# A change to a kernel

A Trainium2 kernel in Tile for eight cores. Each change is traced through the code before it is run; then its result is given, and at the end why.

## The inputs

From the reference program:

~~~python
D_MODEL = 1024
BATCH = 1
SEQ = 512
DEPTH = 1
N_ATTN_HEADS = 8
HEAD_DIM = 64
ATTN_WIDTH = N_ATTN_HEADS * HEAD_DIM
MOBA_BLOCK = 256
MOBA_TOPK = 3
MOBA_Q_BLOCK = 64
N_SGU_GROUPS = 8
SGU_GROUP_DIM = 64
SGU_WIDTH = N_SGU_GROUPS * SGU_GROUP_DIM
SGU_CHUNK = 128
D_FF = 2816
CONV_WIDTH = 3
N_MOD = 6
EPS = 1e-6
IN_WIDTH = 3 * ATTN_WIDTH + 2 * SGU_WIDTH + 2 * D_MODEL
kernel_name = 'hybrid_moba_gmlp_convffn_adaln'
_drawn_inputs = setup_float32
def setup_float32(seed: int = 0) -> dict:
    key = jax.random.key(0)
    ks = jax.random.split(key, 18)
    def nrm(k, shape, scale):
        return jax.random.normal(k, shape, jnp.float32) * scale
    L = DEPTH
    return {
        'x': nrm(ks[0], (BATCH, SEQ, D_MODEL), 1.0),
        'c': nrm(ks[1], (BATCH, D_MODEL), 1.0),
        'w_mod': nrm(ks[2], (L, D_MODEL, N_MOD * D_MODEL), 0.5 * D_MODEL ** -0.5),
        'b_mod': nrm(ks[3], (L, N_MOD * D_MODEL), 0.02),
        'g_mix': 1.0 + nrm(ks[4], (L, D_MODEL), 0.05),
        'w_in': nrm(ks[5], (L, D_MODEL, IN_WIDTH), D_MODEL ** -0.5),
        'g_sgu': 1.0 + nrm(ks[6], (L, SGU_WIDTH), 0.05),
        'w_sgu_s': nrm(ks[7], (L, N_SGU_GROUPS, SGU_CHUNK, SGU_CHUNK), SGU_CHUNK ** -0.5),
        'b_sgu_s': 1.0 + nrm(ks[8], (L, N_SGU_GROUPS, SGU_CHUNK), 0.1),
        'w_attn_br': nrm(ks[9], (L, ATTN_WIDTH, D_MODEL), ATTN_WIDTH ** -0.5),
        'w_sgu_br': nrm(ks[10], (L, SGU_WIDTH, D_MODEL), SGU_WIDTH ** -0.5),
        'w_out': nrm(ks[11], (L, D_MODEL, D_MODEL), D_MODEL ** -0.5),
        'g_ffn': 1.0 + nrm(ks[12], (L, D_MODEL), 0.05),
        'w_up': nrm(ks[13], (L, D_MODEL, 2 * D_FF), D_MODEL ** -0.5),
        'w_conv': nrm(ks[14], (L, CONV_WIDTH, 2 * D_FF), CONV_WIDTH ** -0.5),
        'b_conv': nrm(ks[15], (L, 2 * D_FF), 0.02),
        'w_down': nrm(ks[16], (L, D_FF, D_MODEL), D_FF ** -0.5),
        'g_final': 1.0 + nrm(ks[17], (D_MODEL,), 0.05),
    }
def setup_float32(seed=0):
    import zlib
    import numpy as np
    out = dict(_drawn_inputs(seed))
    spreads = {}
    factors = {'b_mod': 2.904,
     'g_mix': 6.102,
     'g_sgu': 8.0,
     'b_sgu_s': 5.113,
     'g_ffn': 4.069,
     'b_conv': 8.0}
    for name, (base, spread) in spreads.items():
        noise = np.random.default_rng([zlib.crc32(name.encode()), seed]).standard_normal(out[name].shape)
        drawn = base * np.exp(spread * noise) if base else spread * noise
        out[name] = jnp.asarray(drawn.astype(out[name].dtype))
    for name, factor in factors.items():
        out[name] = (out[name] * factor).astype(out[name].dtype)
    return out
def setup_inputs():
    return {k: jnp.asarray(v).astype(jnp.bfloat16) for k, v in setup_float32(0).items()}
~~~

## The kernel

This version passes the check below.

~~~python
import concourse.bass as bass
from concourse.libnrt import PhysicalAddress, get_dma_mask_from_physical, logical_to_physical_core_id
from concourse import mybir
BF = mybir.dt.bfloat16
F32 = mybir.dt.float32
ACT = mybir.ActivationFunctionType
ALU = mybir.AluOpType
AX = mybir.AxisListType
SEQ8 = ("core_a", "core_b", "hbm")
EPS = 1e-6
NEG = -1e30
SYNC = mybir.DependencyInfo(mybir.DependencyClass.Sync, mybir.DependencyReason.DATA)
BLK = [(0, 128), (128, 128), (256, 96)]
def input_shard_spec():
    return {
        "x": (None, SEQ8, None),
        "c": (None, SEQ8),
        "w_mod": (None, SEQ8, None),
        "w_down": (None, SEQ8, None),
        "g_sgu": (None, SEQ8),
        "w_sgu_s": (None, SEQ8, None, None),
        "b_sgu_s": (None, SEQ8, None),
    }
def kernel(tc, ins, outs):
    nc = tc.nc
    V, S, G, T, P = nc.vector, nc.scalar, nc.gpsimd, nc.tensor, nc.sync
    x, c, w_mod, b_mod, g_mix = ins["x"], ins["c"], ins["w_mod"], ins["b_mod"], ins["g_mix"]
    w_in, g_sgu, w_sgu, b_sgu = ins["w_in"], ins["g_sgu"], ins["w_sgu_s"], ins["b_sgu_s"]
    w_ab, w_sb, w_out, g_ffn = ins["w_attn_br"], ins["w_sgu_br"], ins["w_out"], ins["g_ffn"]
    w_up, w_conv, b_conv, w_down, g_fin = ins["w_up"], ins["w_conv"], ins["b_conv"], ins["w_down"], ins["g_final"]
    out = outs[0]
    from contextlib import ExitStack
    es = ExitStack()
    cp = es.enter_context(tc.sbuf_pool(name="cp", bufs=1))
    psp = es.enter_context(tc.psum_pool(name="psp", bufs=8))
    def sb(shape, dt, name):
        return cp.tile(shape, dt, name=name)
    def ps(dt=F32, name="mm"):
        return psp.tile([128, 512 if dt == F32 else 1024], dt, name=name, tag="mm")
    E = mybir.EngineType
    es.enter_context(tc.manual_schedule(engines={E.PE, E.Activation, E.DVE, E.SP, E.Pool}))
    def gate(load, inst):
        tc.add_manual_dep(load.ins, inst.ins.name, SYNC, reason="keep the DMA queues free for the exchange")
        return load
    c_sb = sb([128, 1], BF, "c_sb")
    x_sb = sb([64, 1024], BF, "x_sb")
    wmod = sb([128, 6144], BF, "wmod")
    vec_sb = sb([48, 128], BF, "vec_sb")
    gmx_sb = sb([8, 128], BF, "gmx_sb")
    gff_sb = sb([8, 128], BF, "gff_sb")
    win = sb([128, 8, 576], BF, "win")
    P.dma_start(out=x_sb[:], in_=x[0, :, :])
    S.dma_start(out=c_sb[:], in_=c[0, :].rearrange("(p o) -> p o", o=1))
    S.preload_act_table(ACT.Gelu_apprx_tanh)
    P.dma_start(out=wmod[:, 0:2048], in_=w_mod[0, :, 0:2048])
    S.dma_start(out=vec_sb[:], in_=b_mod[0, :].rearrange("(j p) -> j p", p=128))
    pid = nc.sync.partition_id()
    def load_win(dst, col, n):
        return P.dma_start(out=win[:, :, dst:dst + n],
                           in_=w_in[0, :, bass.ds(pid * n + col, n)].rearrange("(c p) n -> p c n", p=128))
    load_win(0, 0, 64)
    load_win(64, 512, 64)
    P.dma_start(out=gmx_sb[:], in_=g_mix[0, :].rearrange("(j p) -> j p", p=128))
    idf = sb([128, 128], F32, "idf")
    idb = sb([128, 128], BF, "idb")
    ones = sb([128, 128], BF, "ones")
    zer = sb([128, 512], BF, "zer")
    mskN = sb([128, 128], BF, "mskN")
    mskT = sb([128, 128], BF, "mskT")
    mhalf = sb([128, 4], F32, "mhalf")
    epsT = sb([128, 1], F32, "epsT")
    qT = sb([128, 512], BF, "qT"); kT = sb([128, 512], BF, "kT")
    vaug = sb([128, 4, 65], BF, "vaug")
    m16 = sb([128, 16], F32, "m16")
    esel = sb([128, 4, 64], BF, "esel")
    pair = sb([128, 128], F32, "pair")
    G.memset(idf[:], 0.0)
    G.affine_select(out=idf[:], in_=idf[:], compare_op=ALU.not_equal, fill=1.0, base=0, pattern=[[-1, 128]], channel_multiplier=1)
    V.memset(zer[:], 0.0)
    V.memset(ones[:], 1.0)
    V.memset(mhalf[:], -0.5)
    V.memset(epsT[:], EPS)
    V.memset(qT[64:128, :], 0.0)
    V.memset(kT[64:128, :], 0.0)
    V.memset(vaug[:], 1.0)
    V.memset(esel[:], 0.0)
    G.memset(mskN[:], 0.0)
    G.affine_select(out=mskN[:], in_=mskN[:], compare_op=ALU.is_ge, fill=NEG, base=0, pattern=[[-1, 128]], channel_multiplier=1)
    G.memset(mskT[:], 0.0)
    G.affine_select(out=mskT[:], in_=mskT[:], compare_op=ALU.is_ge, fill=NEG, base=0, pattern=[[1, 128]], channel_multiplier=-1)
    def warm(n):
        pwm = ps()
        for _ in range(n):
            T.matmul(pwm[:], lhsT=zer[:, 0:128], rhs=zer[:], start=True, stop=True, skip_group_check=True)
    modA_s = sb([128, 16], F32, "modA_s"); modA_d = sb([128, 8, 16], F32, "modA_d")
    modB_s = sb([128, 24], F32, "modB_s"); modB_d = sb([128, 8, 24], F32, "modB_d")
    modC_s = sb([128, 8], F32, "modC_s"); modC_d = sb([128, 8, 8], F32, "modC_d")
    xn_s = [sb([128, 256], BF, f"xn_s{i}") for i in range(2)]
    xn_d = [sb([128, 8, 256], BF, f"xn_d{i}") for i in range(2)]
    ss_s = sb([128, 4], F32, "ss_s"); ss_d = sb([128, 8, 4], F32, "ss_d")
    gt_s = sb([128, 2, 512], BF, "gt_s"); gt_d = sb([128, 8, 2, 64], BF, "gt_d")
    at_s = sb([128, 512], BF, "at_s"); at_d = sb([128, 8, 64], BF, "at_d")
    h2_s = [sb([128, 256], BF, f"h2_s{i}") for i in range(2)]
    h2_d = [sb([128, 8, 256], BF, f"h2_d{i}") for i in range(2)]
    y_s = [sb([128, 1024], BF, f"y_s{i}") for i in range(4)]
    y_d = [sb([128, 1024], BF, f"y_d{i}") for i in range(4)]
    o_s = sb([128, 512], BF, "o_s"); o_d = sb([128, 8, 512], BF, "o_d")
    cc = es.enter_context(tc.collective(
        replica_groups=[list(range(8))], sems=15,
        shared_outs=[t[:] for t in (modA_d, modB_d, modC_d, *xn_d, ss_d, gt_d, at_d, *h2_d, *y_d, o_d)]))
    nsem = [0]
    def gather(d, s):
        sem = cc.sems[nsem[0]]; nsem[0] += 1
        inc = cc.remote_dma_broadcast_einops(d, s, remote_sem=sem, repeat="R p f -> S p R f")
        cc.wait_inc(sem, inc, acquire=[d])
    def a2a(d, s, pat="R p (S s) -> S p R s"):
        sem = cc.sems[nsem[0]]; nsem[0] += 1
        inc = cc.remote_dma_broadcast_einops(d, s, remote_sem=sem, rearrange=pat)
        cc.wait_inc(sem, inc, acquire=[d])
    warm(5)
    sqx = sb([64, 1024], BF, "sqx"); ssx = sb([64, 2], F32, "ssx"); rsx = sb([64, 1], F32, "rsx")
    tnh = sb([128, 1], F32, "tnh"); chalf = sb([128, 1], F32, "chalf"); cact = sb([128, 1], BF, "cact")
    V.tensor_scalar(chalf[:], c_sb[:], 0.5, None, ALU.mult)
    S.activation(tnh[:], c_sb[:], ACT.Tanh, scale=0.5)
    V.scalar_tensor_tensor(sqx[:, 512:1024], x_sb[:, 512:1024], 1.0, x_sb[:, 512:1024], ALU.mult, ALU.mult, accum_out=ssx[:, 1:2])
    S.activation(sqx[:, 0:512], x_sb[:, 0:512], ACT.Square, accum_out=ssx[:, 0:1])
    V.scalar_tensor_tensor(cact[:], tnh[:], 1.0, chalf[:], ALU.add, ALU.mult)
    ssq = sb([64, 1], F32, "ssq")
    V.tensor_tensor(ssq[:], ssx[:, 0:1], ssx[:, 1:2], ALU.add)
    V.tensor_scalar(ssq[:], ssq[:], 1.0 / 1024, EPS, ALU.mult, ALU.add)
    V.tensor_copy(idb[:], idf[:])
    G.tensor_tensor(rsx[:], ssq[:], mhalf[0:64, 0:1], ALU.pow)
    xn = sb([64, 1024], BF, "xn")
    def mod_mm(j0, n):
        pm = ps()
        for j in range(n):
            T.matmul(pm[:, j:j + 1], lhsT=wmod[:, (j0 + j) * 128:(j0 + j + 1) * 128], rhs=cact[:],
                     start=(j == 0), stop=True, skip_group_check=True)
        return pm
    vec = sb([128, 56], F32, "vec")
    b8 = sb([128, 48], F32, "b8")
    vt = ps(BF)
    T.transpose(vt[:, 0:48], vec_sb[:], idb[0:48, 0:48])
    pmA = mod_mm(0, 16)
    pt = [ps(BF) for _ in range(2)]
    for h in range(2):
        V.tensor_scalar(xn[:, 512 * h:512 * h + 512], x_sb[:, 512 * h:512 * h + 512], rsx[:], None, ALU.mult)
        for k in range(4):
            kk = 4 * h + k
            T.transpose(pt[h][:, k * 64:k * 64 + 64], xn[:, kk * 128:kk * 128 + 128], idb[0:64, 0:64])
    S.activation(vec[:, 0:48], vt[:, 0:48], ACT.Copy)
    V.tensor_copy(xn_s[0][:], pt[0][:, 0:256])
    last_xn = S.activation(xn_s[1][:], pt[1][:, 0:256], ACT.Copy)
    V.tensor_scalar(b8[:], vec[:, 0:48], 0.125, None, ALU.mult)
    V.tensor_tensor(modA_s[:], pmA[:, 0:16], b8[:, 0:16], ALU.add)
    gather(xn_d[0][:], xn_s[0][:])
    gather(modA_d[:], modA_s[:])
    gather(xn_d[1][:], xn_s[1][:])
    mA = sb([128, 16], F32, "mA")
    mB = sb([128, 24], F32, "mB")
    mC = sb([128, 8], F32, "mC")
    wbr = sb([128, 8, 1024], BF, "wbr")
    wo = sb([128, 8, 1024], BF, "wo")
    def load_wbr(i, q):
        p0, w = ((0, w_ab), (64, w_sb))[i]
        return P.dma_start(out=wbr[p0:p0 + 64, :, 512 * q:512 * q + 512],
                           in_=w[0, :, 512 * q:512 * q + 512].rearrange("(r p) n -> p r n", p=64))
    gate(load_win(128, 2048, 64), last_xn)
    load_win(192, 1536, 64)
    load_win(256, 1024, 64)
    load_win(320, 2560, 256)
    wsg = sb([128, 128], BF, "wsg")
    bsg = sb([128, 1], BF, "bsg")
    gsg = sb([128, 64], BF, "gsg")
    P.dma_start(out=wsg[:], in_=w_sgu[0, 0, :, :])
    P.dma_start(out=bsg[:], in_=b_sgu[0, 0, :].rearrange("(p o) -> p o", o=1))
    P.dma_start(out=gsg[:], in_=g_sgu[0:1, :].broadcast_to([128, 64]))
    P.dma_start(out=gff_sb[:], in_=g_ffn[0, :].rearrange("(j p) -> j p", p=128))
    load_wbr(0, 0)
    pt2 = ps(BF)
    for k in range(8):
        T.transpose(pt2[:, k * 64:k * 64 + 64], x_sb[:, k * 128:k * 128 + 128], idb[0:64, 0:64])
    pg1 = ps(BF)
    T.transpose(pg1[:, 0:8], gmx_sb[:], idb[0:8, 0:8])
    V.tensor_copy(vec[:, 48:56], pg1[:, 0:8])
    xT = sb([128, 8, 64], F32, "xT")
    S.activation(xT[:].rearrange("p a b -> p (a b)"), pt2[:, 0:512], ACT.Copy)
    V.tensor_reduce(m16[:], idb[:].rearrange("p (r i) -> p i r", i=16), AX.X, ALU.add)
    V.tensor_tensor(pair[:, 0:64], idf[:, 0:64], idf[:, 64:128], ALU.add)
    V.tensor_copy(pair[:, 64:128], pair[:, 0:64])
    for t in range(4):
        V.tensor_copy(esel[:, t, 16 * t:16 * t + 16], m16[:])
    V.tensor_reduce(mA[:], modA_d[:].rearrange("p r f -> p f r"), AX.X, ALU.add)
    A1 = sb([128, 8], F32, "A1")
    V.scalar_tensor_tensor(A1[:], mA[:, 8:16], 1.0, vec[:, 48:56], ALU.add, ALU.mult)
    hT = sb([128, 8, 512], BF, "hT")
    for k in range(8):
        xnv = xn_d[k // 4][:].rearrange("p r (c s) -> p c r s", c=4)[:, k % 4]
        hk = hT[:, k].rearrange("p (r s) -> p r s", r=8)
        if k in (2, 5, 7):
            S.activation(hk, xnv, ACT.Identity, scale=A1[:, k:k + 1], bias=mA[:, k:k + 1])
        else:
            V.tensor_scalar(hk, xnv, A1[:, k:k + 1], mA[:, k:k + 1], ALU.mult, ALU.add)
    warm(5)
    pq = ps(); pk = ps()
    for i, k in enumerate((0, 1, 2, 3, 4, 6, 5, 7)):
        T.matmul(pq[0:64, :], lhsT=win[:, k, 0:64], rhs=hT[:, k], start=(i == 0), stop=(i == 7))
        T.matmul(pk[64:128, :], lhsT=win[:, k, 64:128], rhs=hT[:, k], start=(i == 0), stop=(i == 7))
    S.activation(qT[0:64, :], pq[0:64, :], ACT.Copy, scale=0.125)
    V.tensor_copy(kT[0:64, :], pk[64:128, :])
    def nat(p, t, w, c0, n, st):
        for k in range(8):
            T.matmul(p[:, w:w + n], lhsT=hT[:, k, t * 128:t * 128 + 128], rhs=win[:, k, c0:c0 + n],
                     start=(k == 0 and st), stop=(k == 7), skip_group_check=True)
    gvu = sb([128, 4, 128], F32, "gvu")
    sqv = sb([128, 4, 64], F32, "sqv")
    negm = sb([128, 4], F32, "negm")
    dg = sb([128, 512], BF, "dg")
    pS = {}
    for i in (3, 2, 1, 0):
        pS[i] = ps()
        n = (i + 1) * 128
        T.matmul(pS[i][:, 0:n], lhsT=qT[:, i * 128:n], rhs=kT[:, 0:n], start=True, stop=False, skip_group_check=True)
        T.matmul(pS[i][:, i * 128:n], lhsT=idb[:], rhs=mskN[:], start=False, stop=True, skip_group_check=True)
    for i in (3, 2, 1, 0):
        V.tensor_reduce(negm[:, i:i + 1], pS[i][:, 0:(i + 1) * 128], AX.X, ALU.max, negate=True)
    pv = [ps() for _ in range(2)]
    for t in range(4):
        nat(pv[t // 2], t, (t % 2) * 128, 128, 128, t % 2 == 0)
    for i in (3, 2):
        S.activation(dg[:, i * 128:i * 128 + 128], idb[:], ACT.Copy, scale=negm[:, i:i + 1])
    S.activation(gvu[:, 0:2], pv[0][:, 0:256].rearrange("p (t n) -> p t n", t=2), ACT.Gelu_apprx_tanh)
    for i in (1, 0):
        S.activation(dg[:, i * 128:i * 128 + 128], idb[:], ACT.Copy, scale=negm[:, i:i + 1])
    S.activation(gvu[:, 2:4], pv[1][:, 0:256].rearrange("p (t n) -> p t n", t=2), ACT.Gelu_apprx_tanh)
    S.preload_act_table(ACT.Exp)
    for t in range(4):
        last_ss = V.scalar_tensor_tensor(sqv[:, t], gvu[:, t, 0:64], 1.0, gvu[:, t, 0:64], ALU.mult, ALU.mult, accum_out=ss_s[:, t:t + 1])
    gather(ss_d[:], ss_s[:])
    PT = sb([128, 4, 512], BF, "PT")
    for kt in (3, 2, 1, 0):
        o = kt * 128
        pT = ps()
        T.matmul(pT[:, o:512], lhsT=kT[:, o:o + 128], rhs=qT[:, o:512], start=True, stop=False, skip_group_check=True)
        T.matmul(pT[:, o:512], lhsT=ones[:], rhs=dg[:, o:512], start=False, stop=False, skip_group_check=True)
        T.matmul(pT[:, o:o + 128], lhsT=idb[:], rhs=mskT[:], start=False, stop=True, skip_group_check=True)
        S.activation(PT[:, kt, o:512], pT[:, o:512], ACT.Exp)
    pvv = ps()
    for t in range(4):
        nat(pvv, t, t * 64, 256, 64, t == 0)
    V.tensor_copy(vaug[:, :, 0:64], pvv[:, 0:256].rearrange("p (t n) -> p t n", t=4))
    wsgT = sb([128, 128], BF, "wsgT")
    gff = sb([128, 8], F32, "gff")
    pw = ps(BF)
    T.transpose(pw[:, 0:128], wsg[:], idb[:])
    T.transpose(pw[:, 128:136], gff_sb[:], idb[0:8, 0:8])
    V.tensor_copy(wsgT[:], pw[:, 0:128])
    V.tensor_copy(gff[:], pw[:, 128:136])
    G.affine_select(out=wsgT[:], in_=wsgT[:], compare_op=ALU.is_ge, fill=0.0, base=0, pattern=[[1, 128]], channel_multiplier=-1)
    pg = [ps() for _ in range(2)]
    def gate_mm(g, ks):
        for k in ks:
            T.matmul(pg[g][:], lhsT=win[:, k, 320 + 128 * g:448 + 128 * g], rhs=hT[:, k], start=(k == 0), stop=(k == 7))
    gate_mm(0, range(8))
    S.activation(gt_s[:, 0], pg[0][:], ACT.Tanh, scale=0.5)
    gate(load_wbr(1, 0), last_ss)
    load_wbr(0, 1)
    comb = sb([128, 4, 128], BF, "comb")
    po = ps()
    for i in range(4):
        for kt in range(i + 1):
            T.matmul(po[:, i * 65:i * 65 + 65], lhsT=PT[:, kt, i * 128:i * 128 + 128], rhs=vaug[:, kt],
                     start=(i == 0 and kt == 0), stop=(kt == i), skip_group_check=True)
    pov = po[:, 0:260].rearrange("p (t n) -> p t n", t=4)
    rec = sb([128, 4, 1], F32, "rec")
    ssr = sb([128, 4], F32, "ssr"); rsv = sb([128, 4], F32, "rsv")
    V.tensor_reduce(ssr[:], ss_d[:].rearrange("p r f -> p f r"), AX.X, ALU.add)
    V.tensor_scalar(ssr[:], ssr[:], 1.0 / 512, EPS, ALU.mult, ALU.add)
    G.tensor_tensor(rsv[:], ssr[:], mhalf[:], ALU.pow)
    vsn = sb([128, 4, 64], BF, "vsn")
    for t in range(4):
        V.scalar_tensor_tensor(vsn[:, t], gvu[:, t, 0:64], rsv[:, t:t + 1], gsg[:], ALU.mult, ALU.mult)
    pmx = ps()
    T.matmul(pmx[:, 0:256], lhsT=wsgT[:], rhs=vsn[:].rearrange("p t n -> p (t n)"), start=True, stop=True)
    V.reciprocal(rec[:], pov[:, :, 64:65])
    last_cmb = V.tensor_tensor(comb[:, :, 0:64], pov[:, :, 0:64], rec[:].broadcast_to([128, 4, 64]), ALU.mult)
    V.scalar_tensor_tensor(comb[:, :, 64:128], pmx[:, 0:256].rearrange("p (t n) -> p t n", t=4), bsg[:], gvu[:, :, 64:128], ALU.add, ALU.mult)
    gate_mm(1, range(4))
    psg = ps(BF)
    for t in range(4):
        T.transpose(psg[:, t * 128:t * 128 + 128], comb[:, t], idb[:])
    V.tensor_scalar(at_s[:], psg[:, 0:512], 0.5, None, ALU.mult)
    a2a(at_d[:], at_s[:])
    gate_mm(1, range(4, 8))
    S.activation(gt_s[:, 1], pg[1][:], ACT.Tanh, scale=0.5)
    S.preload_act_table(ACT.Abs_reciprocal_sqrt)
    a2a(gt_d[:], gt_s[:], "R p g (S s) -> S p R g s")
    gate(load_wbr(1, 1), last_cmb)
    wup = sb([128, 8, 704], BF, "wup")
    wdn = sb([128, 3, 1024], BF, "wdn")
    cv = sb([8, 352], BF, "cv")
    gfb = sb([128, 512], BF, "gfb")
    def load_wo(q):
        P.dma_start(out=wo[:, 2 * q:2 * q + 2], in_=w_out[0, 256 * q:256 * q + 256, :].rearrange("(r p) n -> p r n", p=128))
    def load_wup(kh, h):
        return P.dma_start(out=wup[:, 4 * kh:4 * kh + 4, 352 * h:352 * h + 352],
                           in_=w_up[0, 512 * kh:512 * kh + 512, bass.ds(pid * 352 + 2816 * h, 352)].rearrange("(c p) n -> p c n", p=128))
    load_wo(0)
    load_wo(1)
    P.dma_start(out=wmod[:, 2048:5120], in_=w_mod[0, :, 2048:5120])
    load_wo(2)
    load_wo(3)
    P.dma_start(out=wmod[:, 5120:6144], in_=w_mod[0, :, 5120:6144])
    for h in range(2):
        P.dma_start(out=cv[4 * h:4 * h + 3, :], in_=w_conv[0, :, bass.ds(pid * 352 + 2816 * h, 352)])
        P.dma_start(out=cv[4 * h + 3:4 * h + 4, :], in_=b_conv[0:1, bass.ds(pid * 352 + 2816 * h, 352)])
    for kh in range(2):
        for h in range(2):
            load_wup(kh, h)
    warm(3)
    mT = sb([128, 8, 64], BF, "mT")
    m1 = sb([128, 8, 64], BF, "m1")
    m2 = sb([128, 8, 64], BF, "m2")
    pa = [ps() for _ in range(2)]
    pb = [ps() for _ in range(2)]
    ga = gt_d[:, 0:4].rearrange("p r g s -> p (r g) s")
    gs = gt_d[:, 4:8].rearrange("p r g s -> p (r g) s")
    for h in range(2):
        for cb in range(4):
            col = (4 * h + cb) * 128
            for r in range(8):
                st = (cb == 0 and r == 0)
                T.matmul(pa[h][:, cb * 64:cb * 64 + 64], lhsT=wbr[0:64, r, col:col + 128], rhs=at_d[0:64, r], start=st, stop=(r == 7), skip_group_check=True)
                T.matmul(pb[h][:, cb * 64:cb * 64 + 64], lhsT=wbr[64:128, r, col:col + 128], rhs=at_d[64:128, r], start=st, stop=(r == 7), skip_group_check=True)
        hs = slice(4 * h, 4 * h + 4)
        V.scalar_tensor_tensor(m1[:, hs], ga[:, hs], 1.0, pa[h][:, 0:256].rearrange("p (c s) -> p c s", c=4), ALU.add, ALU.mult)
        V.scalar_tensor_tensor(m2[:, hs], gs[:, hs], 1.0, pb[h][:, 0:256].rearrange("p (c s) -> p c s", c=4), ALU.add, ALU.mult)
        V.tensor_tensor(mT[:, hs], m1[:, hs], m2[:, hs], ALU.add)
    pmB = mod_mm(16, 24)
    V.tensor_tensor(modB_s[:], pmB[:, 0:24], b8[:, 16:40], ALU.add)
    gather(modB_d[:], modB_s[:])
    V.tensor_reduce(mB[:], modB_d[:].rearrange("p r f -> p f r"), AX.X, ALU.add)
    A2 = sb([128, 8], F32, "A2")
    V.scalar_tensor_tensor(A2[:], mB[:, 16:24], 1.0, gff[:], ALU.add, ALU.mult)
    x2 = sb([128, 8, 64], F32, "x2")
    sq2 = sb([128, 8, 64], BF, "sq2")
    x2A = sb([128, 8, 64], F32, "x2A")
    pw2 = [ps() for _ in range(2)]
    for kh in range(2):
        for h in range(2):
            for cb in range(4):
                col = (4 * h + cb) * 128
                for k in range(4 * kh, 4 * kh + 4):
                    T.matmul(pw2[h][:, cb * 64:cb * 64 + 64], lhsT=wo[:, k, col:col + 128], rhs=mT[:, k],
                             start=(cb == 0 and k == 0), stop=(k == 7), skip_group_check=True)
    dgf = sb([128, 1024], F32, "dgf")
    onf = sb([128, 128], F32, "onf")
    gbc = sb([128, 1024], F32, "gbc")
    V.memset(onf[:], 1.0)
    pss = ps()
    for h in range(2):
        hs = slice(4 * h, 4 * h + 4)
        for cb in range(4):
            b = 4 * h + cb
            V.scalar_tensor_tensor(x2[:, b], pw2[h][:, cb * 64:cb * 64 + 64], mB[:, b:b + 1], xT[:, b], ALU.mult, ALU.add)
        S.activation(sq2[:, hs], x2[:, hs], ACT.Square)
        for cb in range(4):
            b = 4 * h + cb
            T.matmul(pss[:, 0:64], lhsT=ones[:], rhs=sq2[:, b], start=(b == 0), stop=(b == 7))
        V.tensor_tensor(x2A[:, hs], x2[:, hs], A2[:, hs].unsqueeze(2).broadcast_to([128, 4, 64]), ALU.mult)
    pmC = mod_mm(40, 8)
    rs2 = sb([128, 64], F32, "rs2")
    S.activation(rs2[:], pss[:, 0:64], ACT.Abs_reciprocal_sqrt, scale=1.0 / 1024, bias=epsT[:])
    S.preload_act_table(ACT.Silu)
    h2t = sb([128, 8, 64], F32, "h2t")
    for h in range(2):
        hs = slice(4 * h, 4 * h + 4)
        V.tensor_tensor(h2t[:, hs], x2A[:, hs], rs2[:].unsqueeze(1).broadcast_to([128, 4, 64]), ALU.mult)
        last_h2 = V.tensor_tensor(h2_s[h][:].rearrange("p (c s) -> p c s", c=4), h2t[:, hs],
                                  mB[:, 8 + 4 * h:12 + 4 * h].unsqueeze(2).broadcast_to([128, 4, 64]), ALU.add)
        gather(h2_d[h][:], h2_s[h][:])
    V.tensor_tensor(modC_s[:], pmC[:, 0:8], b8[:, 40:48], ALU.add)
    gather(modC_d[:], modC_s[:])
    gate(P.dma_start(out=wdn[:, 0:2], in_=w_down[0, 0:256, :].rearrange("(b p) n -> p b n", p=128)), last_h2)
    P.dma_start(out=wdn[0:96, 2], in_=w_down[0, 256:352, :])
    for h in range(2):
        P.dma_start(out=gfb[64 * h:64 * h + 64, :], in_=g_fin[512 * h:512 * h + 512].rearrange("(o n) -> o n", o=1).broadcast_to([64, 512]))
    cvT = sb([128, 3, 8], F32, "cvT")
    pc = ps(BF)
    for b, (o, n) in enumerate(BLK):
        T.transpose(pc[0:n, b * 8:b * 8 + 8], cv[:, o:o + n], idb[0:8, 0:8])
    S.activation(cvT[:, 0:2].rearrange("p b f -> p (b f)"), pc[:, 0:16], ACT.Copy)
    S.activation(cvT[0:96, 2], pc[0:96, 16:24], ACT.Copy)
    pF = ps()
    for cb in range(8):
        hp = 64 * (cb // 4)
        T.matmul(pF[hp:hp + 64, (cb % 4) * 128:(cb % 4) * 128 + 128], lhsT=x2[:, cb], rhs=idf[:],
                 start=(cb % 4 == 0), stop=False, skip_group_check=True)
    V.tensor_reduce(mC[:], modC_d[:].rearrange("p r f -> p f r"), AX.X, ALU.add)
    for cb in range(8):
        V.tensor_scalar(dgf[:, cb * 128:cb * 128 + 128], idf[:], mC[:, cb:cb + 1], None, ALU.mult)
    for h in range(2):
        pgb = ps()
        T.matmul(pgb[:], lhsT=onf[:], rhs=dgf[:, 512 * h:512 * h + 512], start=True, stop=True)
        S.activation(gbc[:, 512 * h:512 * h + 512], pgb[:], ACT.Copy)
    wdg = sb([128, 3, 1024], BF, "wdg")
    for b, (o, n) in enumerate(BLK):
        G.tensor_tensor(wdg[0:n, b], wdn[0:n, b], gbc[0:n], ALU.mult)
    hv = [h2_d[h][:].rearrange("p r (c s) -> p c r s", c=4) for h in range(2)]
    ff = [sb([128, 512], BF, f"ff{b}") for b in range(3)]
    ta = [[sb([128, 512], F32, f"t{b}{g}") for g in range(2)] for b in range(2)]
    sl = [sb([128, 512], F32, f"sl{b}") for b in range(2)]
    def up(pu, b, g, kh):
        o, n = BLK[b]
        for k in range(4 * kh, 4 * kh + 4):
            T.matmul(pu[0:n], lhsT=wup[:, k, 352 * g + o:352 * g + o + n], rhs=hv[kh][:, k % 4], start=(k == 0), stop=(k == 7))
    def conv(pu, b, g):
        o, n = BLK[b]
        tt = ta[b % 2][g]
        w = lambda i: cvT[0:n, b, 4 * g + i:4 * g + i + 1]
        S.activation(tt[0:n], pu[0:n], ACT.Identity, scale=w(2), bias=w(3))
        V.scalar_tensor_tensor(tt[0:n, 1:], pu[0:n, 0:511], w(1), tt[0:n, 1:], ALU.mult, ALU.add)
        V.scalar_tensor_tensor(tt[0:n, 2:], pu[0:n, 0:510], w(0), tt[0:n, 2:], ALU.mult, ALU.add)
    def glu(b):
        n = BLK[b][1]
        S.activation(sl[b % 2][0:n], ta[b % 2][0][0:n], ACT.Silu)
        rows = lambda a: a.rearrange("p (r t i) -> p r t i", t=4, i=16)
        V.tensor_tensor(ff[b][0:n].rearrange("p (t r i) -> p r t i", t=4, i=16), rows(sl[b % 2][0:n]), rows(ta[b % 2][1][0:n]), ALU.mult)
    pus = [ps() for _ in range(2)]
    for g in range(2):
        up(pus[g], 0, g, 0)
    for b in range(3):
        for g in range(2):
            if b:
                pus[g] = ps()
                up(pus[g], b, g, 0)
            up(pus[g], b, g, 1)
            conv(pus[g], b, g)
        glu(b)
    S.preload_act_table(ACT.Abs_reciprocal_sqrt)
    def down(py, t, h, bs):
        for b in bs:
            n = BLK[b][1]
            T.matmul(py[:], lhsT=ff[b][0:n, 128 * t:128 * t + 128],
                     rhs=wdg[0:n, b, 512 * h:512 * h + 512], start=(b == 0), stop=(b == 2))
    order = [(t, h) for t in range(4) for h in range(2)]
    pys = {}
    for t, h in order[0:5]:
        pys[t, h] = ps()
        down(pys[t, h], t, h, (0, 1))
    for t, h in order:
        if (t, h) not in pys:
            pys[t, h] = ps()
            down(pys[t, h], t, h, (0, 1))
        down(pys[t, h], t, h, (2,))
        dst = y_s[t][:, 512 * h:512 * h + 512]
        if h:
            V.tensor_copy(dst, pys[t, h][:])
        else:
            S.activation(dst, pys[t, h][:], ACT.Copy)
        if h:
            a2a(y_d[t][:], y_s[t][:], "R (S i) f -> S (R i) f")
    for t in range(4):
        for h in range(2):
            T.matmul(pF[64 * h:64 * h + 64, :], lhsT=esel[:, t], rhs=y_d[t][:, 512 * h:512 * h + 512],
                     start=False, stop=(t == 3), skip_group_check=True)
    sq3 = sb([128, 512], BF, "sq3")
    ss3 = sb([128, 1], F32, "ss3"); rs3 = sb([128, 1], F32, "rs3")
    S.activation(sq3[:], pF[:], ACT.Square, accum_out=ss3[:])
    pz = ps()
    T.matmul(pz[:, 0:1], lhsT=pair[:], rhs=ss3[:], start=True, stop=True)
    S.activation(rs3[:], pz[:, 0:1], ACT.Abs_reciprocal_sqrt, scale=1.0 / 1024, bias=epsT[:])
    V.scalar_tensor_tensor(o_s[:], pF[:], rs3[:], gfb[:], ALU.mult, ALU.mult)
    gather(o_d[:], o_s[:])
    ov = out[0].rearrange("(r s) (h d) -> h s r d", r=8, h=2)
    P.dma_start(out=ov[0], in_=o_d[0:64])
    S.dma_start(out=ov[1], in_=o_d[64:128])
    es.close()
~~~

## The check

Each version is built for the chip and then run in the instruction-level simulator with its race detector on. The run must end, and the outputs must be finite and agree with the reference within bounds. A version can fail by a data race, a semaphore race, a deadlock, NaN or inf, wrong values, a read of memory that it has not written, or a refusal by the build. The simulator fills memory that was never written with NaN and refuses most reads of bytes that still belong to an earlier tile. Tile gives a tile its slot at its first write; tiles of one tag take their slots in the order in which the code first writes them, while other ready work may be reordered; a deadlock over slots is found when the kernel is built. The race detector takes semaphore waits and drains, with what follows from them, as order. Queue order serves between TensorE's matmuls and transposes, except in the row-tile case below; on another engine it does not order a compute instruction's write after an earlier compute instruction's read, whatever the distance. It also counts as data races, when nothing orders them, two engines on one PSUM bank and 32-partition quadrant, reads included; two matmuls from different row tiles of one tiling mode into one bank and quadrant; and two Pool instructions in which different Q7 cores both read or both write the same 16 partitions, the cores being counted from each operand's start partition. A wait on an engine's compute instruction covers its earlier compute instructions. Most reads of SBUF or PSUM bytes last written under another tensor's name are refused, padding included.

## Change 1, to the kernel above

~~~diff
--- before.py
+++ after.py
@@ -80,10 +80,6 @@
     V.memset(ones[:], 1.0)
     V.memset(mhalf[:], -0.5)
     V.memset(epsT[:], EPS)
-    V.memset(qT[64:128, :], 0.0)
-    V.memset(kT[64:128, :], 0.0)
-    V.memset(vaug[:], 1.0)
-    V.memset(esel[:], 0.0)
     G.memset(mskN[:], 0.0)
     G.affine_select(out=mskN[:], in_=mskN[:], compare_op=ALU.is_ge, fill=NEG, base=0, pattern=[[-1, 128]], channel_multiplier=1)
     G.memset(mskT[:], 0.0)
@@ -93,21 +89,23 @@
         for _ in range(n):
             T.matmul(pwm[:], lhsT=zer[:, 0:128], rhs=zer[:], start=True, stop=True, skip_group_check=True)
     modA_s = sb([128, 16], F32, "modA_s"); modA_d = sb([128, 8, 16], F32, "modA_d")
-    modB_s = sb([128, 24], F32, "modB_s"); modB_d = sb([128, 8, 24], F32, "modB_d")
-    modC_s = sb([128, 8], F32, "modC_s"); modC_d = sb([128, 8, 8], F32, "modC_d")
+    modB_s = sb([128, 32], F32, "modB_s"); modB_d = sb([128, 8, 32], F32, "modB_d")
     xn_s = [sb([128, 256], BF, f"xn_s{i}") for i in range(2)]
     xn_d = [sb([128, 8, 256], BF, f"xn_d{i}") for i in range(2)]
     ss_s = sb([128, 4], F32, "ss_s"); ss_d = sb([128, 8, 4], F32, "ss_d")
     gt_s = sb([128, 2, 512], BF, "gt_s"); gt_d = sb([128, 8, 2, 64], BF, "gt_d")
     at_s = sb([128, 512], BF, "at_s"); at_d = sb([128, 8, 64], BF, "at_d")
-    h2_s = [sb([128, 256], BF, f"h2_s{i}") for i in range(2)]
-    h2_d = [sb([128, 8, 256], BF, f"h2_d{i}") for i in range(2)]
+    h2_s = [sb([128, 128], BF, f"h2_s{i}") for i in range(4)]
+    h2_d = [sb([128, 8, 128], BF, f"h2_d{i}") for i in range(4)]
     y_s = [sb([128, 1024], BF, f"y_s{i}") for i in range(4)]
     y_d = [sb([128, 1024], BF, f"y_d{i}") for i in range(4)]
-    o_s = sb([128, 512], BF, "o_s"); o_d = sb([128, 8, 512], BF, "o_d")
+    o_s = [sb([128, 256], BF, f"o_s{i}") for i in range(2)]
+    o_d = [sb([128, 8, 256], BF, f"o_d{i}") for i in range(2)]
+    for t in o_d:
+        V.memset(t[:], 0.0)
     cc = es.enter_context(tc.collective(
-        replica_groups=[list(range(8))], sems=15,
-        shared_outs=[t[:] for t in (modA_d, modB_d, modC_d, *xn_d, ss_d, gt_d, at_d, *h2_d, *y_d, o_d)]))
+        replica_groups=[list(range(8))], sems=17,
+        shared_outs=[t[:] for t in (modA_d, modB_d, *xn_d, ss_d, gt_d, at_d, *h2_d, *y_d, *o_d)]))
     nsem = [0]
     def gather(d, s):
         sem = cc.sems[nsem[0]]; nsem[0] += 1
@@ -117,7 +115,6 @@
         sem = cc.sems[nsem[0]]; nsem[0] += 1
         inc = cc.remote_dma_broadcast_einops(d, s, remote_sem=sem, rearrange=pat)
         cc.wait_inc(sem, inc, acquire=[d])
-    warm(5)
     sqx = sb([64, 1024], BF, "sqx"); ssx = sb([64, 2], F32, "ssx"); rsx = sb([64, 1], F32, "rsx")
     tnh = sb([128, 1], F32, "tnh"); chalf = sb([128, 1], F32, "chalf"); cact = sb([128, 1], BF, "cact")
     V.tensor_scalar(chalf[:], c_sb[:], 0.5, None, ALU.mult)
@@ -157,8 +154,7 @@
     gather(modA_d[:], modA_s[:])
     gather(xn_d[1][:], xn_s[1][:])
     mA = sb([128, 16], F32, "mA")
-    mB = sb([128, 24], F32, "mB")
-    mC = sb([128, 8], F32, "mC")
+    mB = sb([128, 32], F32, "mB")
     wbr = sb([128, 8, 1024], BF, "wbr")
     wo = sb([128, 8, 1024], BF, "wo")
     def load_wbr(i, q):
@@ -176,7 +172,7 @@
     P.dma_start(out=bsg[:], in_=b_sgu[0, 0, :].rearrange("(p o) -> p o", o=1))
     P.dma_start(out=gsg[:], in_=g_sgu[0:1, :].broadcast_to([128, 64]))
     P.dma_start(out=gff_sb[:], in_=g_ffn[0, :].rearrange("(j p) -> j p", p=128))
-    load_wbr(0, 0)
+    P.dma_start(out=wmod[:, 2048:5120], in_=w_mod[0, :, 2048:5120])
     pt2 = ps(BF)
     for k in range(8):
         T.transpose(pt2[:, k * 64:k * 64 + 64], x_sb[:, k * 128:k * 128 + 128], idb[0:64, 0:64])
@@ -185,6 +181,10 @@
     V.tensor_copy(vec[:, 48:56], pg1[:, 0:8])
     xT = sb([128, 8, 64], F32, "xT")
     S.activation(xT[:].rearrange("p a b -> p (a b)"), pt2[:, 0:512], ACT.Copy)
+    V.memset(qT[64:128, :], 0.0)
+    V.memset(kT[64:128, :], 0.0)
+    V.memset(vaug[:], 1.0)
+    V.memset(esel[:], 0.0)
     V.tensor_reduce(m16[:], idb[:].rearrange("p (r i) -> p i r", i=16), AX.X, ALU.add)
     V.tensor_tensor(pair[:, 0:64], idf[:, 0:64], idf[:, 64:128], ALU.add)
     V.tensor_copy(pair[:, 64:128], pair[:, 0:64])
@@ -201,7 +201,7 @@
             S.activation(hk, xnv, ACT.Identity, scale=A1[:, k:k + 1], bias=mA[:, k:k + 1])
         else:
             V.tensor_scalar(hk, xnv, A1[:, k:k + 1], mA[:, k:k + 1], ALU.mult, ALU.add)
-    warm(5)
+    warm(8)
     pq = ps(); pk = ps()
     for i, k in enumerate((0, 1, 2, 3, 4, 6, 5, 7)):
         T.matmul(pq[0:64, :], lhsT=win[:, k, 0:64], rhs=hT[:, k], start=(i == 0), stop=(i == 7))
@@ -263,7 +263,9 @@
             T.matmul(pg[g][:], lhsT=win[:, k, 320 + 128 * g:448 + 128 * g], rhs=hT[:, k], start=(k == 0), stop=(k == 7))
     gate_mm(0, range(8))
     S.activation(gt_s[:, 0], pg[0][:], ACT.Tanh, scale=0.5)
-    gate(load_wbr(1, 0), last_ss)
+    gate(P.dma_start(out=wmod[:, 5120:6144], in_=w_mod[0, :, 5120:6144]), last_ss)
+    load_wbr(0, 0)
+    load_wbr(1, 0)
     load_wbr(0, 1)
     comb = sb([128, 4, 128], BF, "comb")
     po = ps()
@@ -285,39 +287,43 @@
     V.reciprocal(rec[:], pov[:, :, 64:65])
     last_cmb = V.tensor_tensor(comb[:, :, 0:64], pov[:, :, 0:64], rec[:].broadcast_to([128, 4, 64]), ALU.mult)
     V.scalar_tensor_tensor(comb[:, :, 64:128], pmx[:, 0:256].rearrange("p (t n) -> p t n", t=4), bsg[:], gvu[:, :, 64:128], ALU.add, ALU.mult)
-    gate_mm(1, range(4))
     psg = ps(BF)
     for t in range(4):
         T.transpose(psg[:, t * 128:t * 128 + 128], comb[:, t], idb[:])
-    V.tensor_scalar(at_s[:], psg[:, 0:512], 0.5, None, ALU.mult)
+    last_at = V.tensor_scalar(at_s[:], psg[:, 0:512], 0.5, None, ALU.mult)
     a2a(at_d[:], at_s[:])
-    gate_mm(1, range(4, 8))
-    S.activation(gt_s[:, 1], pg[1][:], ACT.Tanh, scale=0.5)
+    pmB = mod_mm(16, 32)
+    gate_mm(1, range(8))
+    last_gt = S.activation(gt_s[:, 1], pg[1][:], ACT.Tanh, scale=0.5)
+    V.tensor_tensor(modB_s[:], pmB[:, 0:32], b8[:, 16:48], ALU.add)
+    gather(modB_d[:], modB_s[:])
     S.preload_act_table(ACT.Abs_reciprocal_sqrt)
     a2a(gt_d[:], gt_s[:], "R p g (S s) -> S p R g s")
-    gate(load_wbr(1, 1), last_cmb)
+    gate(load_wbr(1, 1), last_at)
     wup = sb([128, 8, 704], BF, "wup")
     wdn = sb([128, 3, 1024], BF, "wdn")
     cv = sb([8, 352], BF, "cv")
     gfb = sb([128, 512], BF, "gfb")
     def load_wo(q):
-        P.dma_start(out=wo[:, 2 * q:2 * q + 2], in_=w_out[0, 256 * q:256 * q + 256, :].rearrange("(r p) n -> p r n", p=128))
+        return P.dma_start(out=wo[:, 2 * q:2 * q + 2], in_=w_out[0, 256 * q:256 * q + 256, :].rearrange("(r p) n -> p r n", p=128))
     def load_wup(kh, h):
         return P.dma_start(out=wup[:, 4 * kh:4 * kh + 4, 352 * h:352 * h + 352],
                            in_=w_up[0, 512 * kh:512 * kh + 512, bass.ds(pid * 352 + 2816 * h, 352)].rearrange("(c p) n -> p c n", p=128))
-    load_wo(0)
-    load_wo(1)
-    P.dma_start(out=wmod[:, 2048:5120], in_=w_mod[0, :, 2048:5120])
-    load_wo(2)
-    load_wo(3)
-    P.dma_start(out=wmod[:, 5120:6144], in_=w_mod[0, :, 5120:6144])
+    gate(load_wo(0), last_gt)
+    for q in range(1, 4):
+        load_wo(q)
     for h in range(2):
         P.dma_start(out=cv[4 * h:4 * h + 3, :], in_=w_conv[0, :, bass.ds(pid * 352 + 2816 * h, 352)])
         P.dma_start(out=cv[4 * h + 3:4 * h + 4, :], in_=b_conv[0:1, bass.ds(pid * 352 + 2816 * h, 352)])
     for kh in range(2):
         for h in range(2):
             load_wup(kh, h)
-    warm(3)
+    V.tensor_reduce(mB[:], modB_d[:].rearrange("p r f -> p f r"), AX.X, ALU.add)
+    A2 = sb([128, 8], F32, "A2")
+    V.scalar_tensor_tensor(A2[:], mB[:, 16:24], 1.0, gff[:], ALU.add, ALU.mult)
+    dgf = sb([128, 1024], BF, "dgf")
+    for cb in range(8):
+        V.tensor_scalar(dgf[:, cb * 128:cb * 128 + 128], idb[:], mB[:, 24 + cb:25 + cb], None, ALU.mult)
     mT = sb([128, 8, 64], BF, "mT")
     m1 = sb([128, 8, 64], BF, "m1")
     m2 = sb([128, 8, 64], BF, "m2")
@@ -336,13 +342,8 @@
         V.scalar_tensor_tensor(m1[:, hs], ga[:, hs], 1.0, pa[h][:, 0:256].rearrange("p (c s) -> p c s", c=4), ALU.add, ALU.mult)
         V.scalar_tensor_tensor(m2[:, hs], gs[:, hs], 1.0, pb[h][:, 0:256].rearrange("p (c s) -> p c s", c=4), ALU.add, ALU.mult)
         V.tensor_tensor(mT[:, hs], m1[:, hs], m2[:, hs], ALU.add)
-    pmB = mod_mm(16, 24)
-    V.tensor_tensor(modB_s[:], pmB[:, 0:24], b8[:, 16:40], ALU.add)
-    gather(modB_d[:], modB_s[:])
-    V.tensor_reduce(mB[:], modB_d[:].rearrange("p r f -> p f r"), AX.X, ALU.add)
-    A2 = sb([128, 8], F32, "A2")
-    V.scalar_tensor_tensor(A2[:], mB[:, 16:24], 1.0, gff[:], ALU.add, ALU.mult)
     x2 = sb([128, 8, 64], F32, "x2")
+    xg = sb([128, 8, 64], F32, "xg")
     sq2 = sb([128, 8, 64], BF, "sq2")
     x2A = sb([128, 8, 64], F32, "x2A")
     pw2 = [ps() for _ in range(2)]
@@ -353,67 +354,54 @@
                 for k in range(4 * kh, 4 * kh + 4):
                     T.matmul(pw2[h][:, cb * 64:cb * 64 + 64], lhsT=wo[:, k, col:col + 128], rhs=mT[:, k],
                              start=(cb == 0 and k == 0), stop=(k == 7), skip_group_check=True)
-    dgf = sb([128, 1024], F32, "dgf")
-    onf = sb([128, 128], F32, "onf")
-    gbc = sb([128, 1024], F32, "gbc")
-    V.memset(onf[:], 1.0)
+    gbc = sb([128, 1024], BF, "gbc")
+    pgb = [ps() for _ in range(2)]
+    for h in range(2):
+        T.matmul(pgb[h][:], lhsT=ones[:], rhs=dgf[:, 512 * h:512 * h + 512], start=True, stop=True)
+    cvT = sb([128, 3, 8], F32, "cvT")
+    pc = ps(BF)
+    for b, (o, n) in enumerate(BLK):
+        T.transpose(pc[0:n, b * 8:b * 8 + 8], cv[:, o:o + n], idb[0:8, 0:8])
+    S.activation(gbc[:, 0:512], pgb[0][:], ACT.Copy)
     pss = ps()
     for h in range(2):
         hs = slice(4 * h, 4 * h + 4)
-        for cb in range(4):
-            b = 4 * h + cb
-            V.scalar_tensor_tensor(x2[:, b], pw2[h][:, cb * 64:cb * 64 + 64], mB[:, b:b + 1], xT[:, b], ALU.mult, ALU.add)
+        V.tensor_tensor(xg[:, hs], pw2[h][:, 0:256].rearrange("p (c s) -> p c s", c=4),
+                        mB[:, hs].unsqueeze(2).broadcast_to([128, 4, 64]), ALU.mult)
+        V.tensor_tensor(x2[:, hs], xg[:, hs], xT[:, hs], ALU.add)
         S.activation(sq2[:, hs], x2[:, hs], ACT.Square)
         for cb in range(4):
             b = 4 * h + cb
             T.matmul(pss[:, 0:64], lhsT=ones[:], rhs=sq2[:, b], start=(b == 0), stop=(b == 7))
         V.tensor_tensor(x2A[:, hs], x2[:, hs], A2[:, hs].unsqueeze(2).broadcast_to([128, 4, 64]), ALU.mult)
-    pmC = mod_mm(40, 8)
     rs2 = sb([128, 64], F32, "rs2")
     S.activation(rs2[:], pss[:, 0:64], ACT.Abs_reciprocal_sqrt, scale=1.0 / 1024, bias=epsT[:])
     S.preload_act_table(ACT.Silu)
     h2t = sb([128, 8, 64], F32, "h2t")
-    for h in range(2):
-        hs = slice(4 * h, 4 * h + 4)
-        V.tensor_tensor(h2t[:, hs], x2A[:, hs], rs2[:].unsqueeze(1).broadcast_to([128, 4, 64]), ALU.mult)
-        last_h2 = V.tensor_tensor(h2_s[h][:].rearrange("p (c s) -> p c s", c=4), h2t[:, hs],
-                                  mB[:, 8 + 4 * h:12 + 4 * h].unsqueeze(2).broadcast_to([128, 4, 64]), ALU.add)
-        gather(h2_d[h][:], h2_s[h][:])
-    V.tensor_tensor(modC_s[:], pmC[:, 0:8], b8[:, 40:48], ALU.add)
-    gather(modC_d[:], modC_s[:])
+    for qd in range(4):
+        hs = slice(2 * qd, 2 * qd + 2)
+        V.tensor_tensor(h2t[:, hs], x2A[:, hs], rs2[:].unsqueeze(1).broadcast_to([128, 2, 64]), ALU.mult)
+        last_h2 = V.tensor_tensor(h2_s[qd][:].rearrange("p (c s) -> p c s", c=2), h2t[:, hs],
+                                  mB[:, 8 + 2 * qd:10 + 2 * qd].unsqueeze(2).broadcast_to([128, 2, 64]), ALU.add)
+        gather(h2_d[qd][:], h2_s[qd][:])
     gate(P.dma_start(out=wdn[:, 0:2], in_=w_down[0, 0:256, :].rearrange("(b p) n -> p b n", p=128)), last_h2)
     P.dma_start(out=wdn[0:96, 2], in_=w_down[0, 256:352, :])
     for h in range(2):
         P.dma_start(out=gfb[64 * h:64 * h + 64, :], in_=g_fin[512 * h:512 * h + 512].rearrange("(o n) -> o n", o=1).broadcast_to([64, 512]))
-    cvT = sb([128, 3, 8], F32, "cvT")
-    pc = ps(BF)
-    for b, (o, n) in enumerate(BLK):
-        T.transpose(pc[0:n, b * 8:b * 8 + 8], cv[:, o:o + n], idb[0:8, 0:8])
     S.activation(cvT[:, 0:2].rearrange("p b f -> p (b f)"), pc[:, 0:16], ACT.Copy)
     S.activation(cvT[0:96, 2], pc[0:96, 16:24], ACT.Copy)
-    pF = ps()
-    for cb in range(8):
-        hp = 64 * (cb // 4)
-        T.matmul(pF[hp:hp + 64, (cb % 4) * 128:(cb % 4) * 128 + 128], lhsT=x2[:, cb], rhs=idf[:],
-                 start=(cb % 4 == 0), stop=False, skip_group_check=True)
-    V.tensor_reduce(mC[:], modC_d[:].rearrange("p r f -> p f r"), AX.X, ALU.add)
-    for cb in range(8):
-        V.tensor_scalar(dgf[:, cb * 128:cb * 128 + 128], idf[:], mC[:, cb:cb + 1], None, ALU.mult)
-    for h in range(2):
-        pgb = ps()
-        T.matmul(pgb[:], lhsT=onf[:], rhs=dgf[:, 512 * h:512 * h + 512], start=True, stop=True)
-        S.activation(gbc[:, 512 * h:512 * h + 512], pgb[:], ACT.Copy)
+    S.activation(gbc[:, 512:1024], pgb[1][:], ACT.Copy)
     wdg = sb([128, 3, 1024], BF, "wdg")
     for b, (o, n) in enumerate(BLK):
         G.tensor_tensor(wdg[0:n, b], wdn[0:n, b], gbc[0:n], ALU.mult)
-    hv = [h2_d[h][:].rearrange("p r (c s) -> p c r s", c=4) for h in range(2)]
+    hv = [h2_d[h][:].rearrange("p r (c s) -> p c r s", c=2) for h in range(4)]
     ff = [sb([128, 512], BF, f"ff{b}") for b in range(3)]
     ta = [[sb([128, 512], F32, f"t{b}{g}") for g in range(2)] for b in range(2)]
     sl = [sb([128, 512], F32, f"sl{b}") for b in range(2)]
-    def up(pu, b, g, kh):
+    def up(pu, b, g, ks):
         o, n = BLK[b]
-        for k in range(4 * kh, 4 * kh + 4):
-            T.matmul(pu[0:n], lhsT=wup[:, k, 352 * g + o:352 * g + o + n], rhs=hv[kh][:, k % 4], start=(k == 0), stop=(k == 7))
+        for k in ks:
+            T.matmul(pu[0:n], lhsT=wup[:, k, 352 * g + o:352 * g + o + n], rhs=hv[k // 2][:, k % 2], start=(k == 0), stop=(k == 7))
     def conv(pu, b, g):
         o, n = BLK[b]
         tt = ta[b % 2][g]
@@ -426,15 +414,15 @@
         S.activation(sl[b % 2][0:n], ta[b % 2][0][0:n], ACT.Silu)
         rows = lambda a: a.rearrange("p (r t i) -> p r t i", t=4, i=16)
         V.tensor_tensor(ff[b][0:n].rearrange("p (t r i) -> p r t i", t=4, i=16), rows(sl[b % 2][0:n]), rows(ta[b % 2][1][0:n]), ALU.mult)
-    pus = [ps() for _ in range(2)]
-    for g in range(2):
-        up(pus[g], 0, g, 0)
     for b in range(3):
+        pus = [ps() for _ in range(2)]
+        if b == 0:
+            for qd in range(4):
+                for g in range(2):
+                    up(pus[g], b, g, (2 * qd, 2 * qd + 1))
         for g in range(2):
             if b:
-                pus[g] = ps()
-                up(pus[g], b, g, 0)
-            up(pus[g], b, g, 1)
+                up(pus[g], b, g, range(8))
             conv(pus[g], b, g)
         glu(b)
     S.preload_act_table(ACT.Abs_reciprocal_sqrt)
@@ -445,7 +433,7 @@
                      rhs=wdg[0:n, b, 512 * h:512 * h + 512], start=(b == 0), stop=(b == 2))
     order = [(t, h) for t in range(4) for h in range(2)]
     pys = {}
-    for t, h in order[0:5]:
+    for t, h in order[0:6]:
         pys[t, h] = ps()
         down(pys[t, h], t, h, (0, 1))
     for t, h in order:
@@ -460,19 +448,46 @@
             S.activation(dst, pys[t, h][:], ACT.Copy)
         if h:
             a2a(y_d[t][:], y_s[t][:], "R (S i) f -> S (R i) f")
-    for t in range(4):
-        for h in range(2):
-            T.matmul(pF[64 * h:64 * h + 64, :], lhsT=esel[:, t], rhs=y_d[t][:, 512 * h:512 * h + 512],
-                     start=False, stop=(t == 3), skip_group_check=True)
+    pF = [ps() for _ in range(2)]
+    for cb in range(8):
+        hp = 64 * (cb // 4)
+        T.matmul(pF[(cb % 4) // 2][hp:hp + 64, (cb % 2) * 128:(cb % 2) * 128 + 128], lhsT=x2[:, cb], rhs=idf[:],
+                 start=(cb % 2 == 0), stop=False, skip_group_check=True)
+    for t in range(4):
+        for j in range(2):
+            for h in range(2):
+                c0 = 512 * h + 256 * j
+                T.matmul(pF[j][64 * h:64 * h + 64, 0:256], lhsT=esel[:, t], rhs=y_d[t][:, c0:c0 + 256],
+                         start=False, stop=(t == 3), skip_group_check=True)
     sq3 = sb([128, 512], BF, "sq3")
-    ss3 = sb([128, 1], F32, "ss3"); rs3 = sb([128, 1], F32, "rs3")
-    S.activation(sq3[:], pF[:], ACT.Square, accum_out=ss3[:])
+    ss3 = [sb([128, 1], F32, f"ss3{j}") for j in range(2)]; rs3 = sb([128, 1], F32, "rs3")
+    x3 = sb([128, 256], F32, "x3")
+    S.activation(sq3[:, 0:256], pF[0][:, 0:256], ACT.Square, accum_out=ss3[0][:])
+    V.tensor_copy(x3[:], pF[1][:, 0:256])
+    V.scalar_tensor_tensor(sq3[:, 256:512], x3[:], 1.0, x3[:], ALU.mult, ALU.mult, accum_out=ss3[1][:])
     pz = ps()
-    T.matmul(pz[:, 0:1], lhsT=pair[:], rhs=ss3[:], start=True, stop=True)
+    for j in range(2):
+        T.matmul(pz[:, 0:1], lhsT=pair[:], rhs=ss3[j][:], start=(j == 0), stop=(j == 1))
     S.activation(rs3[:], pz[:, 0:1], ACT.Abs_reciprocal_sqrt, scale=1.0 / 1024, bias=epsT[:])
-    V.scalar_tensor_tensor(o_s[:], pF[:], rs3[:], gfb[:], ALU.mult, ALU.mult)
-    gather(o_d[:], o_s[:])
-    ov = out[0].rearrange("(r s) (h d) -> h s r d", r=8, h=2)
-    P.dma_start(out=ov[0], in_=o_d[0:64])
-    S.dma_start(out=ov[1], in_=o_d[64:128])
+    V.scalar_tensor_tensor(o_s[0][:], pF[0][:, 0:256], rs3[:], gfb[:, 0:256], ALU.mult, ALU.mult)
+    V.scalar_tensor_tensor(o_s[1][:], x3[:], rs3[:], gfb[:, 256:512], ALU.mult, ALU.mult)
+    def route(arm, a, b):
+        base = arm.logical - arm.logical % 8
+        src, dst = (logical_to_physical_core_id(base + q, arm.node_id_4) for q in (a, b))
+        mask = get_dma_mask_from_physical(src, dst)
+        return PhysicalAddress.from_phys(dst, node_id=arm.node_id_4), mask, bin(mask).count("1")
+    osem = cc.sems[nsem[0]:nsem[0] + 2]
+    for arm in tc.SwitchCoreId([E.Pool], n=128):
+        r = arm.logical % 8
+        to, mask, _ = route(arm, r, 0)
+        for j in range(2):
+            cc.remote_dma(o_d[j][:, r], o_s[j][:], remote_sem=osem[j], pid=to.pnc, routing_id=to.rid, dma_engine_mask=mask)
+        if r == 0:
+            total = sum(route(arm, q, 0)[2] for q in range(8))
+            for j in range(2):
+                cc.wait_inc(osem[j], total, acquire=[o_d[j][:]])
+    ov = out[0].rearrange("(r s) (h j d) -> h j s r d", r=8, h=2, j=2)
+    for j in range(2):
+        P.dma_start(out=ov[0, j], in_=o_d[j][0:64])
+        S.dma_start(out=ov[1, j], in_=o_d[j][64:128])
     es.close()
~~~

### Trace

1. Inventory, in diff order.
 - The memsets of `qT`, `kT`, `vaug`, `esel` move from the head to after the `xT` copy.
 - `modC_*` is merged into `modB_s/modB_d`, now 32 wide. `h2_s/h2_d` become four tiles of 128 columns. `o_s/o_d` become two of 256, with `V.memset(t[:], 0.0)` on each `o_d`. `sems` goes from 15 to 17.
 - The first `warm(5)` and `warm(3)` go; the middle warm becomes 8. `mB` becomes 32 wide.
 - The `wmod`, `wbr` and `wo` loads are reordered and regated on `last_ss`, `last_at`, `last_gt`.
 - `mod_mm(16, 32)` and the modB gather move before the `gt_d` exchange. `gate_mm(1, range(8))` is now in one piece.
 - `mB`, `A2` and `dgf` (now BF) move up. `xg` is added. `gbc` becomes BF and `onf` becomes `ones`. `pgb`, `pc` move up.
 - `up` takes `ks`; `pus` is allocated per block; six early `pys` instead of five.
 - `pF` becomes two tiles built after the down products. `x3` and two `ss3` tiles are new.
 - The last gather becomes `cc.remote_dma` to core 0 inside `tc.SwitchCoreId`; the output view gains `j`.

2. Moved memsets: is any byte read first? `qT[64:128]` and `kT[64:128]` are first read by the `pS` matmuls, after `hT`. `vaug[:, :, 0:64]` is overwritten after the memset, and column 64 keeps 1.0. `esel` gets its `m16` copies directly below. Each write stands before its reader in the trace, so Tile inserts the dependency.

3. Semaphore count. `xn_d[0]`, `modA_d`, `xn_d[1]` take 0–2; `ss_d` 3; `at_d` 4; `modB_d` 5; `gt_d` 6; `h2_d` 7–10; `y_d` 11–14. Then `osem = cc.sems[15:17]`. That is 17, equal to `sems=17`, and no semaphore serves two exchanges.

4. `wmod` supply and possible cycles. `mod_mm(16, 32)` reads columns 16·128 = 2048 to 48·128 = 6144; the two loads cover 2048–5120 and 5120–6144, both traced earlier. The second is gated on `last_ss`, whose ancestors are `gvu` and `pv`, needing only the earlier `win` loads. `load_wbr(1, 1)` waits `last_at`; `load_wo(0)` waits `last_gt`, which needs `gate_mm(1)` and `pmB` ahead of it on TensorE. Nothing in those chains needs a later SP load. No cycle.

5. `pmB` bank: j=0 has start and clears the bank's bits. Columns 1–31 find theirs clear and overwrite, which the Trainium skill's PSUM page gives for a matmul without `first_mm`. `b8[:, 16:48]` has 32 columns. `mB` slices 0:8, 8:16, 16:24, 24:32 match old 16–39 plus old 40–47. All cores issue the gathers in the same order, modB before gt, and `modB_s` does not depend on `gt_d`. So the early `mB` reduce on VectorE cannot starve the gt exchange, whose source is ScalarE's.

6. PSUM slots, eight of tag `mm`, walked in code order. Around the attention tail, `po`, `pmx`, `psg`, `pmB`, `pg[1]` are at most five. Then `pa`, `pb` make four, plus `pw2` at first write; `pa/pb` end at `m1/m2`. Next `pw2`×2, `pgb`×2, `pc`, `pss` make six; `pmC` is gone. Before `pus`, `pc` and `pgb[1]` have their last reads. For b=0 the two `pus` are live; each later pair succeeds the conv reads. Early `pys`: six, beside at most the two `pus` of b=2, whose reads are already traced, so eight at most. Trip 7 (t=3,h=0) comes after six copies. `pF`×2 and `pz` follow. Never more than eight are live in code order, so a released slot always exists.

7. Gate broadcast in bf16. `dgf` = `idb` times `mB[:, 24+cb]`, an F32 pointer scalar, is legal on VectorE. `ones`ᵀ·`dgf` has one nonzero term per column, so only the roundings of `dgf` and `gbc` are added, each about 2⁻⁹ relative. Is that enough to break bounds? `wdn`, `wdg` and `y_s` are already BF, so the error is of the same size as theirs. Small.

8. `xg`/`x2`: VectorE takes one PSUM input, `pw2`, and an SBUF broadcast of `mB`. The arithmetic equals the old `mult`, `add`. `cv` is loaded in rows 0–2, 3, 4–6, 7, all eight, before the `pc` transposes. `pc[0:96, 16:24]` is read only where written.

9. h2 quarters. qd=0 carries k=0,1; qd=3 carries k=6,7; `hv[k // 2][:, k % 2]` with c=2, s=64 matches. For b=0 the loop visits k=0,1 for g=0 and g=1, up to 6,7, each g in its own bank; start is at k=0, stop at k=7. For b=1,2 `range(8)`.

10. `pF` split. cb=0,1 go to `pF[0]` rows 0–63, columns 0 and 128; cb=2,3 to `pF[1]`; cb=4..7 to rows 64–127. Start at even cb clears that bank's two quadrants; odd cb writes clear columns. Does cb=4's start wipe cb=0's bits? It covers partitions 64–127 only, other quadrants. Then `esel` adds columns c0 = 512h+256j: h=1, j=1 gives 768–1023, matching cb=6,7. The sums agree.

11. Bank sharing at the tail: ScalarE reads `pF[0]` while VectorE copies `pF[1]`, different banks. VectorE's read of `pF[0]` needs `rs3`, hence after ScalarE's Square. `pz` accumulates both `ss3` parts through `pair`, so the full 1024-wide sum returns.

12. Last exchange. Could a remote write into core 0's `o_d` meet its memset? The memset precedes `xn_s[0]`'s copy on VectorE; a wait on that copy covers it. Core q sends only after data descended from core 0's broadcasts. Ordered.
 Core r writes `o_d[j][:, r]`, [128,256], matching `o_s[j]`; slots are disjoint. Core 0 waits for the sum of all eight mask counts per semaphore, one wait each, with acquire of `o_d[j]`, before the SP and ACT reads.

13. On cores 1–7 `o_d` holds zeros from the memset, so their `out` is written with zeros: no unwritten read, yet not the result. Whether the check reads any core but 0 is not printed; the explicit memset and routing fit a core-0 result. View: `ov[0, j]` is [64, 8, 256], as `o_d[j][0:64]`; correct.

14. SBUF: `dgf` and `gbc` shrink 2 KiB each, `onf` 512 B goes; `xg` 2 KiB and `x3` 1 KiB come. Net shrink.

15. Weighing. No fault was found. The riskiest access is the remote write into `o_d` read by the output DMAs, closed by `cc.wait_inc(osem[j], total, acquire=[o_d[j][:]])` on core 0 and by the early memset elsewhere. The remaining doubt is the switch arms and the zero outputs of the other cores. The forecast is a pass.

Verdict before the run: it passes the check (chance of passing: 80 in 100).

### Result

The version passed the check.

## Why change 1 passed

A near version read memory that it had not written, or went out of bounds:

~~~text
concourse.bass_interp.WorkerFailure: Worker process crashed during simulation: 2 (exit code 1), 3 (exit code 1), 4 (exit code 1), 5 (exit code 1), 7 (exit code 1), 8 (exit code 1)
Worker 2 raised RuntimeError: Attempt to read data for sbuf tensor o_d0_185 (id: 59) accessed memory that's uninitialized
(The other workers' errors are in this exception's `raised`, and on stderr.)
~~~

From that version to this one:

~~~diff
--- before.py
+++ after.py
@@ -81,8 +81,4 @@
     V.memset(mhalf[:], -0.5)
     V.memset(epsT[:], EPS)
-    V.memset(qT[64:128, :], 0.0)
-    V.memset(kT[64:128, :], 0.0)
-    V.memset(vaug[:], 1.0)
-    V.memset(esel[:], 0.0)
     G.memset(mskN[:], 0.0)
     G.affine_select(out=mskN[:], in_=mskN[:], compare_op=ALU.is_ge, fill=NEG, base=0, pattern=[[-1, 128]], channel_multiplier=1)
@@ -106,4 +102,6 @@
     o_s = [sb([128, 256], BF, f"o_s{i}") for i in range(2)]
     o_d = [sb([128, 8, 256], BF, f"o_d{i}") for i in range(2)]
+    for t in o_d:
+        V.memset(t[:], 0.0)
     cc = es.enter_context(tc.collective(
         replica_groups=[list(range(8))], sems=17,
@@ -184,4 +182,8 @@
     xT = sb([128, 8, 64], F32, "xT")
     S.activation(xT[:].rearrange("p a b -> p (a b)"), pt2[:, 0:512], ACT.Copy)
+    V.memset(qT[64:128, :], 0.0)
+    V.memset(kT[64:128, :], 0.0)
+    V.memset(vaug[:], 1.0)
+    V.memset(esel[:], 0.0)
     V.tensor_reduce(m16[:], idb[:].rearrange("p (r i) -> p i r", i=16), AX.X, ALU.add)
     V.tensor_tensor(pair[:, 0:64], idf[:, 0:64], idf[:, 64:128], ALU.add)
~~~

The riskiest place is the end. Only core 0 receives: each arm does `to, mask, _ = route(arm, r, 0)` and pushes into `o_d[j][:, r]`. The output DMAs such as `P.dma_start(out=ov[0, j], in_=o_d[j][0:64])` stand after the switch, so all eight cores read both `o_d` tiles. On seven of them no remote write into `o_d` ever arrives.

What makes those reads legal is `for t in o_d:` with `V.memset(t[:], 0.0)`. The near version lacked these two lines, and its message reports a read of the uninitialized sbuf tensor `o_d0_185`, raised by worker 2. Workers 2, 3, 4, 5, 7 and 8 crashed. The message does not name the reading instruction, but in the code only the output DMAs read `o_d`. The other lines that differ only move four memsets of other tiles. That unwritten memory is refused comes from the check's description.

On core 0 the memset must not land on received data. It precedes the copy into `xn_s[0]` on VectorE, a wait on an engine's compute instruction covers its earlier compute instructions, and every sender's `o_s` descends from core 0's broadcast.

The reads there wait for the full count: `cc.wait_inc` only declares it, and readers after the join wait for the largest count over the arms, here `total`.

On a chip. No chip run of this version is shown, and a pass in the simulator leaves that open.

The trace in hindsight. The forecast was right. Steps 12 and 13 decided it: the memset is ordered before the remote writes, and it covers the cores that receive nothing.

Step 4 is false in "needing only the earlier `win` loads": `pv` also reads `hT`, which needs the `xn_d` and `modA_d` exchanges and the loads behind them, all earlier, so there is still no cycle.

Step 7 is false in "the roundings of `dgf` and `gbc` are added, each about 2⁻⁹ relative": each product is one bf16 value times 1.0, so the copy to `gbc` is exact. One rounding is added, at most 2⁻⁸.

Step 12 is loose in "one wait each": the call on core 0 only declares the count, and it is the output DMAs that wait for it.

Step 13 left open whether other cores' zeros matter; the pass settles that for this check. Step 7's bounds were a guess, also settled.

To carry over. When a gather to all cores becomes a send to one core while every core still runs the output DMAs, check that the receive buffer is written on the cores that get nothing, and that this write is ordered before the remote writes on the core that does.
